# A change to a kernel

A Trainium2 kernel in Tile for eight cores. Each change is traced through the code before it is run; then its result is given, and at the end why.

## The inputs

From the reference program:

~~~python
D_MODEL = 2048
BATCH = 1
SEQ = 256
DEPTH = 1
SSM_EXPAND = 2
D_INNER = SSM_EXPAND * D_MODEL
SSM_HEAD_DIM = 64
SSM_HEADS = D_INNER // SSM_HEAD_DIM
SSM_GROUPS = 8
SSM_HEADS_PER_GROUP = SSM_HEADS // SSM_GROUPS
SSM_STATE = 128
SSM_CONV = 4
SSM_CHUNK = 256
D_XBC = D_INNER + 2 * SSM_GROUPS * SSM_STATE
ATTN_HEAD_DIM = 128
ATTN_HEADS = D_MODEL // ATTN_HEAD_DIM
D_ATTN = ATTN_HEADS * ATTN_HEAD_DIM
MOBA_BLOCK = 256
MOBA_TOPK = 3
MOBA_QCHUNK = 32
REL_BUCKETS = 32
REL_MAX_DIST = 128
D_FF = 5632
FFN_CONV = 3
EPS = 1e-6
IN_SPLITS = (D_INNER, D_XBC, SSM_HEADS, D_ATTN, D_ATTN, D_ATTN, 2 * D_MODEL)
D_IN_PROJ = sum(IN_SPLITS)
kernel_name = "hybrid_ssd_moba_convffn"
_drawn_inputs = setup_float32
def setup_float32(seed: int = 0) -> dict:
    key = jax.random.key(0)
    ks = jax.random.split(key, 24)
    f32 = jnp.float32
    def nrm(k, shape, scale):
        return jax.random.normal(k, shape, f32) * scale
    dt0 = jnp.exp(jax.random.uniform(ks[5], (DEPTH, SSM_HEADS), f32, math.log(1e-3), math.log(1e-1)))
    return {
        "x": nrm(ks[0], (BATCH, SEQ, D_MODEL), 1.0),
        "attn_norm_w": 1.0 + nrm(ks[1], (DEPTH, D_MODEL), 0.02),
        "w_in": nrm(ks[2], (DEPTH, D_MODEL, D_IN_PROJ), D_MODEL ** -0.5),
        "b_gate": nrm(ks[3], (DEPTH, 2 * D_MODEL), 0.02),
        "ssm_conv_w": nrm(ks[4], (DEPTH, SSM_CONV, D_XBC), SSM_CONV ** -0.5),
        "ssm_conv_b": nrm(ks[6], (DEPTH, D_XBC), 0.02),
        "ssm_dt_bias": dt0 + jnp.log(-jnp.expm1(-dt0)),
        "ssm_a_log": jnp.log(jax.random.uniform(ks[7], (DEPTH, SSM_HEADS), f32, 1.0, 16.0)),
        "ssm_d": 1.0 + nrm(ks[8], (DEPTH, SSM_HEADS), 0.1),
        "ssm_norm_w": 1.0 + nrm(ks[9], (DEPTH, D_INNER), 0.02),
        "q_norm_w": 1.0 + nrm(ks[10], (DEPTH, ATTN_HEAD_DIM), 0.02),
        "k_norm_w": 1.0 + nrm(ks[11], (DEPTH, ATTN_HEAD_DIM), 0.02),
        "rel_bias": nrm(ks[12], (REL_BUCKETS, ATTN_HEADS), 0.5),
        "w_ssm_out": nrm(ks[13], (DEPTH, D_INNER, D_MODEL), D_INNER ** -0.5),
        "w_attn_out": nrm(ks[14], (DEPTH, D_ATTN, D_MODEL), D_ATTN ** -0.5),
        "w_out": nrm(ks[15], (DEPTH, D_MODEL, D_MODEL), D_MODEL ** -0.5),
        "ffn_norm_w": 1.0 + nrm(ks[16], (DEPTH, D_MODEL), 0.02),
        "w_up": nrm(ks[17], (DEPTH, D_MODEL, 2 * D_FF), D_MODEL ** -0.5),
        "ffn_conv_w": nrm(ks[18], (DEPTH, FFN_CONV, 2 * D_FF), FFN_CONV ** -0.5),
        "ffn_conv_b": nrm(ks[19], (DEPTH, 2 * D_FF), 0.02),
        "w_down": nrm(ks[20], (DEPTH, D_FF, D_MODEL), D_FF ** -0.5),
    }
def setup_float32(seed=0):
    import zlib
    import numpy as np
    out = dict(_drawn_inputs(seed))
    spreads = {}
    factors = {'attn_norm_w': 3.18,
     'b_gate': 8.0,
     'ssm_conv_b': 3.889,
     'ssm_norm_w': 5.463,
     'q_norm_w': 8.0,
     'k_norm_w': 8.0,
     'ffn_norm_w': 4.356,
     'ffn_conv_b': 4.303,
     'ssm_d': 42.442}
    for name, (base, spread) in spreads.items():
        noise = np.random.default_rng([zlib.crc32(name.encode()), seed]).standard_normal(out[name].shape)
        drawn = base * np.exp(spread * noise) if base else spread * noise
        out[name] = __import__('jax').numpy.asarray(drawn.astype(out[name].dtype))
    for name, factor in factors.items():
        out[name] = (out[name] * factor).astype(out[name].dtype)
    return out
def setup_inputs():
    return {k: jnp.asarray(v).astype(jnp.bfloat16) for k, v in setup_float32(0).items()}
~~~

## The kernel

This version passes the check below. Parts that the changes do not touch are left out, as marked.

~~~python
import math
import ml_dtypes
import numpy as np
import concourse.bass as bass
from concourse import mybir
AX = ("core_a", "core_b", "hbm")
F32 = mybir.dt.float32
BF = mybir.dt.bfloat16
ACT = mybir.ActivationFunctionType
ALU = mybir.AluOpType
D = 2048
S = 256
KT = 16
NEG = -1e30
EPS = 1e-6
OFF_Z, OFF_X = 0, 4096
OFF_B, OFF_C = 8192, 9216
OFF_DT = 10240
OFF_Q = 10304
OFF_K, OFF_V = OFF_Q + 2048, OFF_Q + 4096
OFF_G = OFF_Q + 6144
GROUPS = [list(range(8))]
# ... lines 23 to 35 left out
def _bucket(dist):
    n = np.maximum(dist, 0)
    nf = np.maximum(n, 1).astype(np.float32)
    large = 16 + (np.log(nf / np.float32(16)) / np.float32(math.log(8)) * np.float32(16)).astype(np.int32)
    large = np.minimum(large, 31)
    return np.where(n < 16, n, large)
def _consts():
# ... lines 43 to 50 left out
    for h in range(8):
        for part in range(3):
            big[part * 8 + h, h * 128:(h + 1) * 128] = 1.0
    dist = 255 - np.arange(384)
    bk = _bucket(dist)
    for j in range(384):
        big[bk[j] if dist[j] >= 0 else 32, 1024 + j] = 1.0
    return bf.astype(ml_dtypes.bfloat16), big.astype(ml_dtypes.bfloat16)
def kernel(tc, ins, outs):
    nc = tc.nc
    V, A, P, T, SY = nc.vector, nc.scalar, nc.gpsimd, nc.tensor, nc.sync
# ... lines 62 to 66 left out
    def cols(w, off, n, stride):
        return w[0][:, bass.ds(ps_ * stride + off, n)].rearrange("(k p) n -> p k n", p=128)
    from contextlib import ExitStack
    with ExitStack() as root:
        root.enter_context(tc.manual_schedule(engines={mybir.EngineType.PE, mybir.EngineType.Activation, mybir.EngineType.DVE, mybir.EngineType.Pool, mybir.EngineType.SP}))
        const = root.enter_context(tc.tile_pool(name="const", bufs=1))
        wts = root.enter_context(tc.tile_pool(name="wts", bufs=1))
        exch = root.enter_context(tc.tile_pool(name="exch", bufs=1))
        keep = root.enter_context(tc.tile_pool(name="keep", bufs=1))
        dram = root.enter_context(tc.tile_pool(name="dram", bufs=1, space=bass.MemoryType.DRAM))
        pmm = root.enter_context(tc.tile_pool(name="pmm", bufs=4, space=bass.MemoryType.PSUM))
        paux = root.enter_context(tc.tile_pool(name="paux", bufs=4, space=bass.MemoryType.PSUM))
        def mm_ps(name):
            return pmm.tile([128, 512], F32, tag="mm", name=name)
        def aux_ps(name, dt=F32):
            return paux.tile([128, 512 if dt == F32 else 1024], dt, tag="aux", name=name)
        ph1 = ExitStack()
        p1 = ph1.enter_context(tc.tile_pool(name="p1", bufs=1))
        p0 = ph1.enter_context(tc.tile_pool(name="p0", bufs=1))
        wz = p1.tile([128, 256], BF, name="wz")
        V.memset(wz[:], 0.0)
        pw = paux.tile([128, 512], F32, tag="aux", name="ps_warm")
        for _ in range(14):
            T.matmul(pw[:, 0:256], lhsT=wz[:, 0:128], rhs=wz[:], start=True, stop=True)
        dum = p1.tile([128, 1], BF, name="dum")
        chain = []
        def after(inst, dep, why):
            tc.add_manual_dep(inst.ins, dep.ins.name, mybir.DependencyInfo(mybir.DependencyClass.Sync, mybir.DependencyReason.DATA), reason=why)
        def wdma(dst, src, depth=3):
            d = SY.dma_start(out=dst, in_=src)
            if len(chain) >= depth:
                after(d, chain[-depth], "bounded weight prefetch depth")
            chain.append(d)
            return d
        cbf = const.tile([128, 512], BF, name="cbf")
        ident, triu, ones, tmask = cbf[:, 0:128], cbf[:, 128:256], cbf[:, 256:384], cbf[:, 128:512]
        x = p0.tile([128, 2, D], BF, name="x", offset=0)
        xin = ins["x"][0].rearrange("(t p) n -> p t n", p=128)
        v1 = const.tile([16, 128], BF, name="v1")
# ... lines 106 to 113 left out
        va = const.tile([6, 5, 128], BF, name="va")
        dtb = const.tile([128, 2, 8], BF, name="dtb")
        cw = ins["ssm_conv_w"][0]
        cb_ = ins["ssm_conv_b"][0]
        vc = const.tile([8, 128], BF, name="vc")
        qkb = const.tile([128, 2, 128], BF, name="qkb")
        tab = const.tile([64, 2], BF, name="tab")
        cbig = const.tile([128, 1408], BF, name="cbig")
        P.memset(cbig[32:64, 0:1024], 0.0)
        P.memset(cbig[64:128, 0:1024], 0.0)
        dcol = const.tile([128, 4], BF, name="dcol")
        sel, oh = cbig[:, 0:1024], cbig[0:64, 1024:1408]
        vg = const.tile([6, 128], BF, name="vg")
        xsl = p1.tile([128, 2, 256], BF, name="xsl")
        vb = const.tile([11, 4, 128], BF, name="vb")
# ... lines 129 to 164 left out
        def sdma(n):
            with nc.allow_non_contiguous_dma(reason="few tiny vectors"):
                for _ in range(min(n, len(smalls_))):
                    d, sr = smalls_.pop(0)
                    SY.dma_start(out=d, in_=sr)
        w_in = ins["w_in"]
        def wt(off, shape, name, dt=BF):
            return wts.tile(shape, dt, name=name, offset=off)
        w_dt = const.tile([128, KT, 8], BF, name="w_dt")
# ... lines 174 to 178 left out
        w_k = wt(49152, [128, KT, 256], "w_k")
        w_v = wt(57344, [128, KT, 256], "w_v")
        w_g = wt(65536, [128, 2, KT, 256], "w_g")
        for q in range(4):
            if q == 0:
                for i in range(2):
                    SY.dma_start(out=w_xs[:, 2 * i:2 * i + 2, :], in_=cols(w_in, OFF_X, 512, 512)[:, 2 * i:2 * i + 2, :])
            else:
                wdma(w_xs[:, 4 * q:4 * q + 4, :], cols(w_in, OFF_X, 512, 512)[:, 4 * q:4 * q + 4, :])
            if q == 1:
# ... lines 189 to 200 left out
        wdma(w_c[:], cols(w_in, OFF_C, 128, 128))
        for w_, off in ((w_q, OFF_Q), (w_k, OFF_K), (w_v, OFF_V)):
            for q in range(2):
                wdma(w_[:, 8 * q:8 * q + 8, :], cols(w_in, off, 256, 256)[:, 8 * q:8 * q + 8, :])
# ... lines 205 to 209 left out
        xpad = p1.tile([128, 2, 4, 256], BF, name="xpad")
        onec = const.tile([128, 1], F32, name="onec")
        V.memset(onec[:], 1.0)
        mhalf = const.tile([128, 1], F32, name="mhalf")
        V.memset(mhalf[:], -0.5)
        spl = p1.tile([128, 2, 128], BF, name="spl")
        P.memset(spl[:], 0.0)
        P.memset(xpad[:], 0.0)
        def rsqrt(dst, src, n):
            P.tensor_tensor(dst, src, mhalf[:].to_broadcast([128, n]), ALU.pow)
        def hilo(dst, src):
            V.tensor_copy(dst[:, 0, :], src)
            V.tensor_tensor(dst[:, 1, :], src, dst[:, 0, :], ALU.subtract)
        def bcast(ps, hl, i):
            for part in range(2):
                T.matmul(ps, lhsT=hl[:, part, i:i + 1].to_broadcast([128, 128]), rhs=ident, start=(part == 0), stop=(part == 1))
        anw = const.tile([128, 16], F32, name="anw")
        ssq = p1.tile([128, 2, 2], F32, name="ssq")
        rx = p1.tile([128, 2], F32, name="rx")
        junk = p0.tile([128, 2, 1024], BF, name="junk", offset=8192)
        hT = p1.tile([128, KT, S], BF, name="hT")
        def x_T(g):
            pt = aux_ps(f"ps_xT{g}", BF)
            pt = pt[:, 0:512].rearrange("p (k n) -> p k n", k=2)
            for t in range(2):
                for j in range(2):
                    T.transpose(pt[:, j, t * 128:(t + 1) * 128], x[:, t, (2 * g + j) * 128:(2 * g + j + 1) * 128], ident)
            if g == 0:
                ps1 = aux_ps("ps_v1", BF)
                T.transpose(ps1[:, 0:16], v1[:], ident[0:16, 0:16])
                V.tensor_copy(anw[:], ps1[:, 0:16])
            for j in range(2):
                k = 2 * g + j
                if g % 2 == 1:
                    A.activation(hT[:, k, :], pt[:, j, :], ACT.Copy, scale=anw[:, k:k + 1])
                else:
                    V.tensor_scalar(hT[:, k, :], pt[:, j, :], anw[:, k:k + 1], None, ALU.mult)
        pxs = [mm_ps(f"ps_xs{j}") for j in range(4)]
        def xs_part(k0, k1):
            for j in range(4):
                for k in range(k0, k1):
                    T.matmul(pxs[j][:, 0:S], lhsT=w_xs[:, k, j * 128:(j + 1) * 128], rhs=hT[:, k, :], start=(k == 0), stop=(k == KT - 1))
        def xs_quarter(q):
            xs_part(4 * q, 4 * q + 4)
# ... lines 254 to 270 left out
        rbx = p1.tile([128, S], F32, name="rbx")
        rxh = p1.tile([128, 2, 2], BF, name="rxh")
        hilo(rxh, rx[:])
        e1s = exch.tile([128, 8, 4, S], BF, name="e1s", offset=0)
        e1a = exch.tile([128, 8, 2, S], BF, name="e1a", offset=16384)
        ctx1 = tc.collective(replica_groups=GROUPS, shared_outs=[e1s[:], e1a[:]], sems=2)
        cc = ctx1.__enter__()
        xsT = p1.tile([128, 4, S], BF, name="xsT")
        bcT = p1.tile([128, 2, S], BF, name="bcT")
        vav = const.tile([128, 40], F32, name="vav")
        cvw = lambda k, j: vav[:, 8 * k + j:8 * k + j + 1]
        cvb = lambda j: vav[:, 32 + j:33 + j]
        def proj(w, ps):
            for k in range(KT):
                T.matmul(ps, lhsT=w(k), rhs=hT[:, k, :], start=(k == 0), stop=(k == KT - 1))
        def conv_a(ps):
            u0 = p1.tile([128, S], F32, tag="u0", name="u0", bufs=4)
            V.tensor_tensor(u0[:], ps, rbx[:], ALU.mult)
            return u0
        def conv_b(j, u0):
            acc = p1.tile([128, S], F32, tag="acc", name="acc", bufs=4)
            A.activation(acc[:], u0[:], ACT.Identity, bias=cvb(j), scale=cvw(3, j))
            return acc
        def conv_c(j, u0, acc):
            for sh in (1, 2, 3):
                V.scalar_tensor_tensor(acc[:, sh:S], u0[:, 0:S - sh], cvw(3 - sh, j), acc[:, sh:S], ALU.mult, ALU.add)
# ... lines 297 to 303 left out
        for k in range(5):
            T.transpose(pva[:, 8 * k:8 * k + 6], va[:, k, :], ident[0:6, 0:6])
        V.tensor_copy(vav[:].rearrange("p (k j) -> p k j", k=5)[:, :, 0:6], pva[:, 0:40].rearrange("p (k j) -> p k j", k=5)[:, :, 0:6])
        pdt = aux_ps("ps_dt")
# ... lines 308 to 310 left out
        def conv_pair(js, us, accs, shs=(1, 2, 3)):
            for sh in shs:
                for j, u0, acc in zip(js, us, accs):
                    V.scalar_tensor_tensor(acc[:, sh:S], u0[:, 0:S - sh], cvw(3 - sh, j), acc[:, sh:S], ALU.mult, ALU.add)
        u = [None] * 6
        ac = [None] * 6
        dtr = p1.tile([128, 2, 8], F32, name="dtr")
        dt = p1.tile([128, 2, 8], F32, name="dt")
        dte = p1.tile([128, 2, 8], F32, name="dte")
        dtA = p1.tile([128, 2, 8], F32, name="dtA")
        aneg = p1.tile([128, 8], F32, name="aneg")
# ... lines 322 to 335 left out
        rx2 = p1.tile([128, 2], F32, name="rx2")
        acs = p1.tile([128, 2, 8], F32, name="acs")
        nacs = p1.tile([128, 2, 8], F32, name="nacs")
        res = p1.tile([128, 2, 8], F32, name="res")
        dtp = p1.tile([128, 2, 24], BF, name="dtp")
        def split3(dst, src):
            P.tensor_copy(dst[:, :, 0:8], src[:])
            P.tensor_tensor(res[:], src[:], dst[:, :, 0:8], ALU.subtract)
            P.tensor_copy(dst[:, :, 8:16], res[:])
            P.tensor_tensor(res[:], res[:], dst[:, :, 8:16], ALU.subtract)
            P.tensor_copy(dst[:, :, 16:24], res[:])
        tabb = const.tile([64, 2, 128], BF, name="tabb")
# ... lines 348 to 350 left out
        def small_acs():
            pac = aux_ps("ps_acs")
            T.matmul(pac[:, 0:24], lhsT=triu, rhs=dtp[:, 0, :], start=True, stop=True)
            T.matmul(pac[:, 24:48], lhsT=ones, rhs=dtp[:, 0, :], start=True, stop=False)
            T.matmul(pac[:, 24:48], lhsT=triu, rhs=dtp[:, 1, :], start=False, stop=True)
            V.tensor_reduce(acs[:], pac[:, 0:48].rearrange("p (t a h) -> p t h a", t=2, a=3), mybir.AxisListType.X, ALU.add)
            P.tensor_scalar(nacs[:], acs[:], -1.0, None, ALU.mult)
            split3(spl, acs)
        splT = p1.tile([128, S], BF, name="splT")
        def small_spl():
            psp = aux_ps("ps_spl", BF)
            for t in range(2):
                T.transpose(psp[:, 128 * t:128 * t + 128], spl[:, t, :], ident)
            V.tensor_copy(splT[:], psp[:, 0:S])
        def small_x(t):
            pxx = aux_ps(f"ps_X{t}", BF)
            for j in range(4):
                T.transpose(pxx[:, j * 128:(j + 1) * 128], xsT[:, j, t * 128:(t + 1) * 128], ident)
            for j in range(4):
                dst = xpad[:, t, j, :].rearrange("p (q e) -> p q e", q=4)[:, 0::3, :]
                src = pxx[:, j * 128:(j + 1) * 128].rearrange("p (q e) -> p q e", q=2)
                V.tensor_tensor(dst, src, dt[:, t, 2 * j:2 * j + 2].unsqueeze(2).to_broadcast([128, 2, 64]), ALU.mult)
        cbt = p1.tile([128, 384], BF, name="cbt")
        def small_cb():
            pcb = aux_ps("ps_cb")
            T.matmul(pcb[:, 0:256], lhsT=bcT[:, 0, 0:128], rhs=bcT[:, 1, :], start=True, stop=True)
            T.matmul(pcb[:, 256:384], lhsT=bcT[:, 0, 128:256], rhs=bcT[:, 1, 128:256], start=True, stop=True)
            V.tensor_tensor(cbt[:], pcb[:, 0:384], tmask, ALU.mult)
        tz = p1.tile([128, 2, 384], BF, name="tz")
        tzd = dram.tile([2, 128 * 384], BF, name="tzd")
        bt = p1.tile([128, 2, 256], BF, name="bt")
        nrw = const.tile([128, 8], F32, name="nrw")
        dcf = const.tile([128, 4], F32, name="dcf")
        wbc = const.tile([128, 2, 128], F32, name="wbc")
        nrmw = lambda j: nrw[:, j:j + 1]
        def small_tz():
            for h in range(2):
                ptz = aux_ps(f"ps_tz{h}")
                T.matmul(ptz[:, 0:384], lhsT=tabb[:, h, :], rhs=oh, start=True, stop=True)
                A.activation(tz[:, h, :], ptz[:, 0:384], ACT.Copy)
        def tz_dma():
            for h in range(2):
                P.dma_start(out=tzd[h].rearrange("(p n) -> p n", p=128), in_=tz[:, h, :])
            for h in range(2):
                P.dma_start(out=bt[:, h, :], in_=tzd[h, 127:127 + 128 * 383].rearrange("(p r) -> p r", r=383)[:, 0:256])
        def small_vc():
            pvc = aux_ps("ps_vc", BF)
            T.transpose(pvc[:, 0:4], vc[0:4, :], ident[0:4, 0:4])
            V.tensor_copy(nrw[:, 0:4], pvc[:, 0:4])
            V.tensor_copy(dcf[:], dcol[:])
            V.tensor_scalar(wbc[:, 0, :], qkb[:, 0, :], 128.0 ** -0.5, None, ALU.mult)
            V.tensor_copy(wbc[:, 1, :], qkb[:, 1, :])
        yz = p0.tile([128, 4, S], F32, name="yz", offset=6144)
        ex = p0.tile([128, 8, 384], BF, name="ex", offset=0)
        mx = p0.tile([128, 8, 384], BF, name="mx", offset=10240)
        def decay(h):
            pa = aux_ps(f"ps_al{h}")
            T.matmul(pa[:, 0:256], lhsT=sel[:, h * 128:(h + 1) * 128], rhs=splT[:], start=True, stop=True)
            dm = p1.tile([128, 384], F32, tag="dm", name="dm", bufs=2)
            for t, (a, b) in enumerate(((0, 256), (256, 384))):
                src = pa[:, 0:256] if t == 0 else pa[:, 128:256]
                if h in (1, 4):
                    A.activation(dm[:, a:b], src, ACT.Relu, bias=acs[:, t, h:h + 1], scale=-1.0)
                else:
                    V.tensor_scalar(dm[:, a:b], src, nacs[:, t, h:h + 1], 0.0, ALU.add, ALU.min)
            A.activation(ex[:, h, :], dm[:], ACT.Exp, scale=-1.0 if h in (1, 4) else 1.0)
        def decay_m(h):
            eng = P if h in (5, 7) else V
            eng.tensor_tensor(mx[:, h, :], ex[:, h, :], cbt[:], ALU.mult)
        qs = p1.tile([128, 2, 4], F32, name="qs")
        sqj = p1.tile([128, 128], BF, name="sqj")
        qn = [p1.tile([128, 4, 128], F32, name=f"qn{t}") for t in range(2)]
        qhl = [p1.tile([128, 2, 4, 128], BF, name=f"qhl{t}") for t in range(2)]
        qkT = p1.tile([128, 2, 4, S], BF, name="qkT")
        vtok = p1.tile([128, 2, 256], BF, name="vtok")
        pqk = [None, None]
        def tokproj(t, w, ps, k0=0, k1=KT):
            for k in range(k0, k1):
                T.matmul(ps, lhsT=hT[:, k, t * 128:(t + 1) * 128], rhs=w[:, k, :], start=(k == 0), stop=(k == KT - 1))
        def qk_sq(t, h):
            A.activation(sqj[:], pqk[t][:, h * 128:(h + 1) * 128], ACT.Square, accum_out=qs[:, t, h:h + 1])
        qr = p1.tile([128, 2, 4], F32, name="qr")
        def qk_pow(t):
            V.tensor_scalar(qs[:, t, :], qs[:, t, :], rx2[:, t:t + 1], EPS, ALU.mult, ALU.add)
            rsqrt(qr[:, t, :], qs[:, t, :], 4)
        def qk_apply(t):
            V.tensor_scalar(qr[:, t, :], qr[:, t, :], rx[:, t:t + 1], None, ALU.mult)
            for h in range(4):
                V.scalar_tensor_tensor(qn[t][:, h, :], pqk[t][:, h * 128:(h + 1) * 128], qr[:, t, h:h + 1], wbc[:, h // 2, :], ALU.mult, ALU.mult)
            A.activation(qhl[t][:, 0], qn[t][:], ACT.Copy)
        def qk_lo(t, eng=V):
            eng.tensor_tensor(qhl[t][:, 1], qn[t][:], qhl[t][:, 0], ALU.subtract)
        def qk_T(t):
            ptq = aux_ps(f"ps_qT{t}", BF).rearrange("p (a h n) -> p a h n", a=2, h=4)
            for a in range(2):
                for h in range(4):
                    T.transpose(ptq[:, a, h, :], qhl[t][:, a, h, :], ident)
            for a in range(2):
                dst = qkT[:, a, :, t * 128:(t + 1) * 128]
                if t == 1 and a == 0:
                    A.activation(dst, ptq[:, a], ACT.Copy)
                else:
                    V.tensor_copy(dst, ptq[:, a])
        ysq = p1.tile([128, 4, S], BF, name="ysq")
        yg = p1.tile([128, 4, S], BF, name="yg")
        def ssm_y(j):
            py = aux_ps(f"ps_y{j}")
            for q in range(2):
                h = 2 * j + q
                T.matmul(py[:, 0:256], lhsT=xpad[:, 0, j, q * 128:(q + 1) * 128], rhs=mx[:, h, 0:256], start=(q == 0), stop=False)
                T.matmul(py[:, 128:256], lhsT=xpad[:, 1, j, q * 128:(q + 1) * 128], rhs=mx[:, h, 256:384], start=False, stop=(q == 1))
            V.scalar_tensor_tensor(yz[:, j, :], xsT[:, j, :], dcf[:, j:j + 1], py[:, 0:256], ALU.mult, ALU.add)
        def ssm_y2(j):
            V.tensor_tensor(yz[:, j, :], yz[:, j, :], sz[:, j, :], ALU.mult)
            A.activation(ysq[:, j, :], yz[:, j, :], ACT.Square)
        sz = p1.tile([128, 4, S], BF, name="sz")
        pz = [mm_ps(f"ps_z{j}") for j in range(4)]
        def z_quarter(q):
            for j in range(4):
                for k in range(4 * q, 4 * q + 4):
                    T.matmul(pz[j][:, 0:S], lhsT=w_z[:, k, j * 128:(j + 1) * 128], rhs=hT[:, k, :], start=(k == 0), stop=(k == KT - 1))
        def proj_part(w, ps, k0, k1):
            for k in range(k0, k1):
                T.matmul(ps, lhsT=w[:, k, :], rhs=hT[:, k, :], start=(k == 0), stop=(k == KT - 1))
# ... lines 475 to 491 left out
        pb_ = mm_ps("ps_b")
        proj_part(w_b, pb_[:, 0:S], 0, 8)
        decay(0)
        decay(1)
        proj_part(w_b, pb_[:, 0:S], 8, 16)
        u[4] = conv_a(pb_[:, 0:S])
        ac[4] = conv_b(4, u[4])
        decay(2)
        decay(3)
        pc_ = mm_ps("ps_c")
        proj_part(w_c, pc_[:, 0:S], 0, 8)
        decay(4)
        decay(5)
        proj_part(w_c, pc_[:, 0:S], 8, 16)
        u[5] = conv_a(pc_[:, 0:S])
        ac[5] = conv_b(5, u[5])
        decay(6)
        decay(7)
        conv_pair((4, 5), u[4:6], ac[4:6])
        for j in range(2):
            A.activation(bcT[:, j, :], ac[4 + j][:], ACT.Silu)
        for j in range(4):
            A.activation(sz[:, j, :], yz[:, j, :], ACT.Silu)
        pqk[0] = mm_ps("ps_qk0")
        tokproj(0, w_q, pqk[0][:, 0:256])
        tokproj(0, w_k, pqk[0][:, 256:512])
        pqk[1] = mm_ps("ps_qk1")
        tokproj(1, w_q, pqk[1][:, 0:256], 0, 12)
        small_cb()
        small_vc()
        for h in range(8):
            decay_m(h)
        for h in range(4):
            qk_sq(0, h)
        qk_pow(0)
        tokproj(1, w_q, pqk[1][:, 0:256], 12, 16)
        tokproj(1, w_k, pqk[1][:, 256:512], 0, 8)
        for j in range(4):
            ssm_y(j)
            if j >= 1:
                ssm_y2(j - 1)
        ssm_y2(3)
        tokproj(1, w_k, pqk[1][:, 256:512], 8, 16)
        for h in range(4):
            qk_sq(1, h)
        pv = mm_ps("ps_v")
        tokproj(0, w_v, pv[:, 0:256], 0, 8)
        pyn = aux_ps("ps_yn")
        for t in range(2):
            for j in range(4):
                T.matmul(pyn[:, t:t + 1], lhsT=ysq[:, j, t * 128:(t + 1) * 128], rhs=ones[:, 0:1], start=(j == 0), stop=(j == 3))
        ryc = p1.tile([128, 2], F32, name="ryc")
        V.tensor_scalar(ryc[:], pyn[:, 0:2], 1.0 / 512, EPS, ALU.mult, ALU.add)
        rsqrt(ryc[:], ryc[:], 2)
        tokproj(0, w_v, pv[:, 0:256], 8, 16)
        qk_pow(1)
        qk_apply(0)
        ryh = p1.tile([128, 2, 2], BF, name="ryh")
        hilo(ryh, ryc[:])
        qk_apply(1)
        qk_lo(0)
        tokproj(1, w_v, pv[:, 256:512])
        pry = aux_ps("ps_ry")
        for t in range(2):
            bcast(pry[:, t * 128:(t + 1) * 128], ryh, t)
        qk_lo(1, P)
        for j in range(4):
            last_yg = V.scalar_tensor_tensor(yg[:, j, :], yz[:, j, :], nrmw(j), pry[:, 0:S], ALU.mult, ALU.mult)
        inc_s = cc.remote_dma_broadcast_einops(e1s[:], yg[:], remote_sem=cc.sems[0], repeat="R p m f -> S p R m f")
        for t in range(2):
            A.activation(vtok[:, t, :], pv[:, 256 * t:256 * t + 256], ACT.Copy, scale=rx[:, t:t + 1])
        w_so = wt(0, [128, 32, 256], "w_so")
        w_ao = wt(16384, [128, 16, 256], "w_ao")
        w_o = wt(24576, [128, 16, 256], "w_o")
        w_u1 = wt(32768, [128, 16, 768], "w_u1")
        w_u2 = wt(75776, [128, 16, 384], "w_u2")
        w_u0 = wt(88064, [128, 16, 256], "w_u0")
        kpn = lambda w: w[0].rearrange("(k p) n -> p k n", p=128)
        for q in range(4):
            wdma(w_so[:, 8 * q:8 * q + 8, :], kpn(ins["w_ssm_out"])[:, 8 * q:8 * q + 8, :])
        d_ao, d_o = kpn(ins["w_attn_out"]), kpn(ins["w_out"])
        wdma(w_ao[:, 0:8, :], d_ao[:, 0:8, :])
        after(wdma(w_ao[:, 8:16, :], d_ao[:, 8:16, :]), last_yg, "the exchange goes first")
        wdma(w_o[:, 0:8, :], d_o[:, 0:8, :])
        w_up = ins["w_up"]
        ucol = lambda off, n: w_up[0][:, bass.ds(ps_ * 704 + off, n)].rearrange("(k p) n -> p k n", p=128)
        up_chunks = [(w_o[:, 8:16, :], d_o[:, 8:16, :])]
        for q in range(2):
            up_chunks.append((w_u0[:, 8 * q:8 * q + 8, :], ucol(5632, 256)[:, 8 * q:8 * q + 8, :]))
        for q in range(2):
            up_chunks.append((w_u1[:, 8 * q:8 * q + 8, 0:320], ucol(0, 320)[:, 8 * q:8 * q + 8, :]))
        for q in range(4):
            up_chunks.append((w_u1[:, 4 * q:4 * q + 4, 320:768], ucol(5632 + 256, 448)[:, 4 * q:4 * q + 4, :]))
        for q in range(4):
            up_chunks.append((w_u2[:, 4 * q:4 * q + 4, :], ucol(320, 384)[:, 4 * q:4 * q + 4, :]))
        def up_load(n, gate_inst=None, depth=2):
            for i in range(n):
                d_ = wdma(*up_chunks.pop(0), depth=depth)
                if i == 0 and gate_inst is not None:
                    after(d_, gate_inst, "the exchange goes first")
        gate = keep.tile([128, 2, 2, S], BF, name="gate")
        hbg = const.tile([128, 4], F32, name="hbg")
        fnc = const.tile([128, 2], F32, name="fnc")
        fnw = lambda j: fnc[:, j:j + 1]
        def small_vg():
            pvg = aux_ps("ps_vg", BF)
            T.transpose(pvg[:, 0:6], vg[:], ident[0:6, 0:6])
            A.activation(hbg[:], pvg[:, 0:4], ACT.Copy, scale=0.5)
            A.activation(fnc[:], pvg[:, 4:6], ACT.Copy)
        def gate_part(ps, b, m, k0, k1):
            for k in range(k0, k1):
                T.matmul(ps[:, 0:S], lhsT=w_g[:, b, k, m * 128:(m + 1) * 128], rhs=hT[:, k, :], start=(k == 0), stop=(k == KT - 1))
        def gate_mm(b, m):
            ps = mm_ps(f"ps_g{b}{m}")
            proj(lambda k: w_g[:, b, k, m * 128:(m + 1) * 128], ps[:, 0:S])
            return ps
        def gate_post(b, m, ps):
            gr = p1.tile([128, S], F32, tag="u0", name="gr", bufs=4)
            V.tensor_tensor(gr[:], ps[:, 0:S], rbx[:], ALU.mult)
            A.activation(gr[:], gr[:], ACT.Tanh, bias=hbg[:, 2 * b + m:2 * b + m + 1], scale=0.5)
            P.tensor_scalar(gate[:, b, m, :], gr[:], 0.5, 0.5, ALU.mult, ALU.add)
        ao = p1.tile([128, 2, S], BF, name="ao")
        segs = ((0, 128, 0, 128), (128, 384, 128, 256))
        sc = [None, None]
        prs = [None, None]
        prT = [None, None]
        def scores(h):
            sc[h] = aux_ps(f"ps_sc{h}")
            qh, kh = qkT[:, 0, h, :], qkT[:, 0, 2 + h, :]
            ql, kl = qkT[:, 1, h, :], qkT[:, 1, 2 + h, :]
            for (o0, o1, q0, k1) in segs:
                T.matmul(sc[h][:, o0:o1], lhsT=qh[:, q0:q0 + 128], rhs=kh[:, 0:k1], start=True, stop=False)
                T.matmul(sc[h][:, o0:o1], lhsT=qh[:, q0:q0 + 128], rhs=kl[:, 0:k1], start=False, stop=False)
                T.matmul(sc[h][:, o0:o1], lhsT=ql[:, q0:q0 + 128], rhs=kh[:, 0:k1], start=False, stop=False)
                T.matmul(sc[h][:, o0:o1], lhsT=ident, rhs=bt[:, h, 256 - k1:256], start=False, stop=True)
        def softmax(h):
            pr = p1.tile([128, 384], BF, tag="pr", name="pr", bufs=2)
            st = p1.tile([128, 6], F32, tag="st", name="st", bufs=2)
            for t, (a, b) in enumerate(((0, 128), (128, 384))):
                V.tensor_reduce(st[:, t:t + 1], sc[h][:, a:b], mybir.AxisListType.X, ALU.max, negate=True)
                A.activation(pr[:, a:b], sc[h][:, a:b], ACT.Exp, bias=st[:, t:t + 1], accum_out=st[:, 2 + t:3 + t])
            prs[h] = (pr, st)
        def softmax2(h):
            pr, st = prs[h]
            V.reciprocal(st[:, 4:6], st[:, 2:4])
            for t, (a, b) in enumerate(((0, 128), (128, 384))):
                V.tensor_scalar(pr[:, a:b], pr[:, a:b], st[:, 4 + t:5 + t], None, ALU.mult)
        def probs_T(h):
            pr = prs[h][0]
            ppt = aux_ps(f"ps_pT{h}", BF)
            for b in range(3):
                T.transpose(ppt[:, b * 128:(b + 1) * 128], pr[:, b * 128:(b + 1) * 128], ident)
            prT[h] = p1.tile([128, 384], BF, tag="prT", name="prT", bufs=2)
            V.tensor_copy(prT[h][:], ppt[:, 0:384])
        def attn_out(h):
            po = aux_ps(f"ps_o{h}")
            T.matmul(po[:, 0:256], lhsT=vtok[:, 0, h * 128:(h + 1) * 128], rhs=prT[h][:, 0:256], start=True, stop=False)
            T.matmul(po[:, 128:256], lhsT=vtok[:, 1, h * 128:(h + 1) * 128], rhs=prT[h][:, 256:384], start=False, stop=True)
            return A.activation(ao[:, h, :], po[:, 0:256], ACT.Copy)
        HV = 128
        NA = 160
        half = lambda hf: slice(hf * HV, hf * HV + HV)
        pop = {}
        def out_ssm(hf, m, k0=0, k1=32):
            if k0 == 0:
                pop[hf, m] = mm_ps(f"ps_op{hf}{m}")
            for k in range(k0, k1):
                T.matmul(pop[hf, m][:, 0:128], lhsT=w_so[:, k, m * 128:(m + 1) * 128], rhs=e1s[:, k // 4, k % 4, half(hf)], start=(k == 0), stop=(k == 31))
        xres = keep.tile([128, 2, S], F32, name="xres")
        vbv = const.tile([128, 64], F32, name="vbv")
        fcw = lambda k, j: vbv[:, 16 * k + j:16 * k + j + 1]
        fcb = lambda j: vbv[:, 48 + j:49 + j]
        def small_late():
            pxr = aux_ps("ps_xr", BF)
            for m in range(2):
                for t in range(2):
                    T.transpose(pxr[:, m * 256 + t * 128:m * 256 + t * 128 + 128], xsl[:, t, m * 128:(m + 1) * 128], ident)
            A.activation(xres[:], pxr[:, 0:512].rearrange("p (m n) -> p m n", m=2), ACT.Copy)
            pvb = aux_ps("ps_vb", BF)
            for k in range(4):
                T.transpose(pvb[:, 16 * k:16 * k + 11], vb[:, k, :], ident[0:11, 0:11])
            A.activation(vbv[:].rearrange("p (k j) -> p k j", k=4)[:, :, 0:11], pvb[:, 0:64].rearrange("p (k j) -> p k j", k=4)[:, :, 0:11], ACT.Copy)
        small_vg()
        small_late()
        g00 = mm_ps("ps_g00")
        gate_part(g00, 0, 0, 0, 10)
        qk_T(0)
        qk_T(1)
        gate_part(g00, 0, 0, 10, KT)
        gate_post(0, 0, g00)
        scores(0)
        softmax(0)
        scores(1)
        softmax(1)
        softmax2(0)
        softmax2(1)
        g01 = gate_mm(0, 1)
        g10 = gate_mm(1, 0)
        probs_T(0)
        probs_T(1)
        g11 = mm_ps("ps_g11")
        for k in range(8):
            T.matmul(g11[:, 0:S], lhsT=w_g[:, 1, k, 128:256], rhs=hT[:, k, :], start=(k == 0), stop=False)
        attn_out(0)
        last_ao = attn_out(1)
        inc_a = cc.remote_dma_broadcast_einops(e1a[:], ao[:], remote_sem=cc.sems[1], repeat="R p m f -> S p R m f")
        up_load(3, last_ao)
        for k in range(8, KT):
            T.matmul(g11[:, 0:S], lhsT=w_g[:, 1, k, 128:256], rhs=hT[:, k, :], start=False, stop=(k == KT - 1))
        gate_post(0, 1, g01)
        gate_post(1, 0, g10)
        gate_post(1, 1, g11)
        cc.wait_inc(cc.sems[0], inc_s, acquire=[e1s[:]])
        out_ssm(0, 0)
        out_ssm(0, 1)
        cc.wait_inc(cc.sems[1], inc_a, acquire=[e1a[:]])
        ctx1.__exit__(None, None, None)
        ph1.close()
        p2 = root.enter_context(tc.tile_pool(name="p2", bufs=1, reuse_waits="tile"))
        e2 = [p2.tile([128, 8, 2, HV], BF, name=f"e2{i}") for i in range(2)]
        e3 = [[p2.tile([128, 8, HV], BF, name=f"e3{i}{m}") for m in range(2)] for i in range(2)]
        e3s = [p2.tile([128, 8, 2], BF, name=f"e3s{i}") for i in range(2)]
        ctx2 = tc.collective(replica_groups=GROUPS, shared_outs=[e2[0][:], e2[1][:], e3[0][0][:], e3[0][1][:], e3[1][0][:], e3[1][1][:], e3s[0][:], e3s[1][:]], sems=8)
        cc = ctx2.__enter__()
        ypay = [p2.tile([128, 2, HV], BF, name=f"ypay{i}") for i in range(2)]
        hpay = [p2.tile([128, 2, HV], BF, name=f"hpay{i}") for i in range(2)]
        spay = [p2.tile([128, 2], BF, name=f"spay{i}") for i in range(2)]
        x1 = keep.tile([128, 2, S], F32, name="x1")
        x1h = p2.tile([128, 2, 2, S], BF, name="x1h")
        def x1_split(hf):
            P.tensor_copy(x1h[:, 0, :, half(hf)], x1[:, :, half(hf)])
            P.tensor_tensor(x1h[:, 1, :, half(hf)], x1[:, :, half(hf)], x1h[:, 0, :, half(hf)], ALU.subtract)
        HB = "R p m f -> S p R m f"
        sqx = p2.tile([128, 2, S], BF, name="sqx")
        def out_attn(hf):
            for m in range(2):
                for k in range(16):
                    T.matmul(pop[hf, m][:, 128:256], lhsT=w_ao[:, k, m * 128:(m + 1) * 128], rhs=e1a[:, k // 2, k % 2, half(hf)], start=(k == 0), stop=(k == 15))
                t1 = p2.tile([128, HV], F32, tag="t1", name="t1", bufs=2)
                t2 = p2.tile([128, HV], F32, tag="t2", name="t2", bufs=2)
                V.tensor_tensor(t1[:], pop[hf, m][:, 0:128], gate[:, 0, m, half(hf)], ALU.mult)
                V.tensor_tensor(t2[:], pop[hf, m][:, 128:256], gate[:, 1, m, half(hf)], ALU.mult)
                last = V.tensor_tensor(ypay[hf][:, m, :], t1[:], t2[:], ALU.add)
            inc = cc.remote_dma_broadcast_einops(e2[hf][:], ypay[hf][:], remote_sem=cc.sems[hf], repeat=HB)
            up_load(2 if hf == 0 else 3, last)
            cc.wait_inc(cc.sems[hf], inc, acquire=[e2[hf][:]])
        def out_w(hf):
            for m in range(2):
                ps = aux_ps(f"ps_wo{hf}{m}")
                for k in range(16):
                    T.matmul(ps[:, 0:128], lhsT=w_o[:, k, m * 128:(m + 1) * 128], rhs=e2[hf][:, k // 2, k % 2, :], start=(k == 0), stop=(k == 15))
                V.tensor_tensor(x1[:, m, half(hf)], ps[:, 0:128], xres[:, m, half(hf)], ALU.add)
                last_h = V.tensor_scalar(hpay[hf][:, m, :], x1[:, m, half(hf)], fnw(m), None, ALU.mult)
                A.activation(sqx[:, m, half(hf)], x1[:, m, half(hf)], ACT.Square)
                inc = cc.remote_dma_broadcast_einops(e3[hf][m][:], hpay[hf][:, m, :], remote_sem=cc.sems[4 + 2 * hf + m], repeat="R p f -> S p R f")
                if m == 1:
                    up_load(2 if hf == 0 else 3, last_h)
                cc.wait_inc(cc.sems[4 + 2 * hf + m], inc, acquire=[e3[hf][m][:]])
            return last_h
        def out_stat(hf):
            pq = aux_ps(f"ps_sx{hf}")
            for m in range(2):
                T.matmul(pq[:, 0:1], lhsT=sqx[:, m, half(hf)], rhs=ones[:, 0:1], start=(m == 0), stop=(m == 1))
            V.tensor_copy(spay[hf][:, 0:1], pq[:, 0:1])
            V.tensor_tensor(spay[hf][:, 1:2], pq[:, 0:1], spay[hf][:, 0:1], ALU.subtract)
            inc = cc.remote_dma_broadcast_einops(e3s[hf][:], spay[hf][:], remote_sem=cc.sems[2 + hf], repeat="R p f -> S p R f")
            cc.wait_inc(cc.sems[2 + hf], inc, acquire=[e3s[hf][:]])
        rb = p2.tile([128, S], F32, name="rb")
        ssx = p2.tile([128, 2], F32, name="ssx")
        rbh = [p2.tile([128, 2, 1], BF, name=f"rbh{i}") for i in range(2)]
        def out_r(hf):
            c = ssx[:, hf:hf + 1]
            V.tensor_reduce(c, e3s[hf][:], mybir.AxisListType.XY, ALU.add)
            V.tensor_scalar(c, c, 1.0 / D, EPS, ALU.mult, ALU.add)
            rsqrt(c, c, 1)
            hilo(rbh[hf], c)
        def out_rb(hf):
            prb = aux_ps(f"ps_rb{hf}")
            bcast(prb[:, 0:128], rbh[hf], 0)
            A.activation(rb[:, half(hf)], prb[:, 0:128], ACT.Copy)
        out_attn(0)
        out_ssm(1, 0)
        out_ssm(1, 1, 0, 20)
        out_w(0)
        out_ssm(1, 1, 20, 32)
        out_stat(0)
        x1_split(0)
        out_attn(1)
        e4 = [[exch.tile([128, 8, 3, HV], BF, name=f"e4{i}{p}", offset=12288 * i + 6144 * p) for p in range(2)] for i in range(2)]
        e5 = p2.tile([128, 8, 256], BF, name="e5")
        e5a = p2.tile([128, 8, NA], BF, name="e5a")
        e5b = p2.tile([128, 8, 256 - NA], BF, name="e5b")
        apay = [[p2.tile([128, 3, HV], BF, name=f"apay{i}{p}") for p in range(2)] for i in range(2)]
        for i in range(2):
            P.memset(apay[i][0][64:128, 2, :], 0.0)
        pb = p2.tile([128, 11, S + 2], F32, name="pb")
        P.memset(pb[:, :, 0:2], 0.0)
        JO = (0, 6, 1, 7, 5, 8, 9, 10, 2, 3, 4)
        PIECE = {0: (0, 0), 1: (0, 1), 5: (0, 2), 2: (1, 0), 3: (1, 1), 4: (1, 2)}
        sg = {}
        upv = {}
        def up_mm(hf, i, mid=None):
            j = JO[i]
            ps = mm_ps(f"ps_u{hf}_{j}") if i % 2 == 0 else aux_ps(f"ps_u{hf}_{j}")
            for i_, k in enumerate(list(range(0, KT, 2)) + list(range(1, KT, 2))):
                if i_ == 14 and mid is not None:
                    mid()
                if j in (6, 7):
                    lw = w_u0[:, k, (j - 6) * 128:(j - 5) * 128]
                elif j in (2, 3, 4):
                    lw = w_u2[:, k, (j - 2) * 128:(j - 1) * 128]
                else:
                    o_ = {0: 0, 1: 128, 5: 256, 8: 384, 9: 512, 10: 640}[j]
                    lw = w_u1[:, k, o_:o_ + 128]
                T.matmul(ps[:, 0:HV], lhsT=lw, rhs=e3[hf][k % 2][:, k // 2, :], start=(i_ == 0), stop=(i_ == KT - 1))
            return ps
        def up_post(hf, i, ps):
            j = JO[i]
            o = 2 + hf * HV
            V.tensor_tensor(pb[:, j, o:o + HV], ps[:, 0:HV], rb[:, hf * HV:hf * HV + HV], ALU.mult)
            ua = p2.tile([128, HV], F32, tag="ua", name="ua", bufs=14)
            A.activation(ua[:], pb[:, j, o:o + HV], ACT.Identity, bias=fcb(j), scale=fcw(2, j))
            if i > 4:
                return ua, None
            ub = p2.tile([128, HV], F32, tag="ub", name="ub", bufs=4)
            A.activation(ub[:], pb[:, j, o - 1:o - 1 + HV], ACT.Copy, scale=fcw(1, j))
            return ua, ub
        def up_post2(hf, i, ua):
            j = JO[i]
            o = 2 + hf * HV
            ua, ub = ua
            V.scalar_tensor_tensor(ua[:], pb[:, j, o - 2:o - 2 + HV], fcw(0, j), ua[:], ALU.mult, ALU.add)
            if ub is None:
                V.scalar_tensor_tensor(ua[:], pb[:, j, o - 1:o - 1 + HV], fcw(1, j), ua[:], ALU.mult, ALU.add)
            else:
                P.tensor_tensor(ua[:], ua[:], ub[:], ALU.add)
            if j < 5:
                g = p2.tile([128, HV], F32, tag="sg", name="sg", bufs=4)
                A.activation(g[:], ua[:], ACT.Silu)
                sg[hf, j] = g
                if j > 1:
                    pc, sl = PIECE[j]
                    P.tensor_tensor(apay[hf][pc][:, sl, :], g[:], upv.pop((hf, j))[:], ALU.mult)
                    if j == 4:
# ... lines 836 to 841 left out
            else:
                g = p2.tile([128, HV], F32, tag="sg", name="sg", bufs=4)
                A.activation(g[0:64, :], ua[0:64, :], ACT.Silu)
                up = p2.tile([128, HV], F32, tag="up5", name="up5", bufs=2)
                A.activation(up[0:64, :], ua[64:128, :], ACT.Copy)
                P.tensor_tensor(apay[hf][0][0:64, 2, :], g[0:64, :], up[0:64, :], ALU.mult)
                send_act(hf, 0)
        def send_act(hf, pc):
            inc = cc.remote_dma_broadcast_einops(e4[hf][pc][:], apay[hf][pc][:], remote_sem=cc.sems[2 * hf + pc], repeat=HB)
            cc.wait_inc(cc.sems[2 * hf + pc], inc, acquire=[e4[hf][pc][:]])
        pend = []
        pend2 = []
        def drain(n_keep, depth=3):
            while len(pend) > n_keep:
                hf, i, ps = pend.pop(0)
                pend2.append((hf, i, up_post(hf, i, ps)))
                while len(pend2) > depth:
                    up_post2(*pend2.pop(0))
        for i in range(3):
            pend.append((0, i, up_mm(0, i)))
        out_r(0)
        out_rb(0)
        pend.append((0, 3, up_mm(0, 3)))
        drain(2)
        last_h = out_w(1)
        w_d0 = wt(57344, [128, 6, 6, 256], "w_d0")
        w_d1 = wt(0, [128, 2, 6, 256], "w_d1")
        wdv = ins["w_down"][0].rearrange("(c r) n -> c r n", c=8)
        for dst, c0, cn in ((w_d0, 0, 6), (w_d1, 6, 2)):
            for c in range(cn):
                d_ = wdma(dst[:, c, 0:2, :], wdv[c0 + c, 0:256, :].rearrange("(j p) n -> p j n", p=128), depth=6)
                if c0 + c == 0:
                    after(d_, last_h, "keep the fabric free for the x1 exchange")
                wdma(dst[:, c, 2:5, :], wdv[c0 + c, 320:704, :].rearrange("(j p) n -> p j n", p=128), depth=6)
            wdma(dst[0:64, :, 5, :], wdv[c0:c0 + cn, 256:320, :].rearrange("c p n -> p c n"), depth=6)
            P.memset(dst[64:128, :, 5, :], 0.0)
        drain(1)
        pend.append((0, 4, up_mm(0, 4, mid=lambda: out_stat(1))))
        drain(1)
        x1_split(1)
        for i in range(5, 8):
            pend.append((0, i, up_mm(0, i)))
            drain(1)
        out_r(1)
        ctx2.__exit__(None, None, None)
        ctx3 = tc.collective(replica_groups=GROUPS, shared_outs=[e4[0][0][:], e4[0][1][:], e4[1][0][:], e4[1][1][:], e5[:], e5a[:], e5b[:]], sems=7)
        cc = ctx3.__enter__()
        for i in range(8):
            pend.append((1, i, up_mm(1, i)))
            if i == 1:
                out_rb(1)
            drain(1)
        for hf in range(2):
            for i in range(8, 11):
                pend.append((hf, i, up_mm(hf, i)))
                drain(0, 1)
        while pend2:
            up_post2(*pend2.pop(0))
        order = [(r, j) for j in (0, 1, 5, 2, 3, 4) for r in range(8)]
        outv = out[0].rearrange("p (r f) -> p r f", r=8)
        def down(hf, c0, c1, po, dst, sem):
            ts_ = half(hf)
            for m in range(2):
                a, b = max(c0, m * 128), min(c1, m * 128 + 128)
                if a < b:
                    for part in range(2):
                        T.matmul(po[:, a - c0:b - c0], lhsT=x1h[:, part, m, ts_], rhs=ident[:, a - m * 128:b - m * 128], start=(a == c0 and part == 0), stop=False)
            for n_, (r, j) in enumerate(order):
                wd = w_d0[:, r] if r < 6 else w_d1[:, r - 6]
                pc, sl = PIECE[j]
                T.matmul(po[:, 0:c1 - c0], lhsT=e4[hf][pc][:, r, sl, :], rhs=wd[:, j, c0:c1], start=False, stop=(n_ == 47))
            ob = p2.tile([128, c1 - c0], BF, name=f"ob{hf}{c0}")
            A.activation(ob[:], po[:, 0:c1 - c0], ACT.Copy)
            inc = cc.remote_dma_broadcast_einops(dst[:], ob[:], remote_sem=cc.sems[sem], repeat="R p f -> S p R f")
            cc.wait_inc(cc.sems[sem], inc, acquire=[dst[:]])
            with nc.allow_non_contiguous_dma(reason="column pieces of the output"):
                SY.dma_start(out=outv[ts_, :, c0:c1], in_=dst[:])
        down(0, 0, 256, mm_ps("ps_dn0"), e5, 4)
        down(1, 0, NA, mm_ps("ps_dn1"), e5a, 5)
        down(1, NA, 256, mm_ps("ps_dn2"), e5b, 6)
        ctx3.__exit__(None, None, None)
~~~

## The check

Each version is built for the chip and then run in the instruction-level simulator with its race detector on. The run must end, and the outputs must be finite and agree with the reference within bounds. A version can fail by a data race, a semaphore race, a deadlock, NaN or inf, wrong values, a read of memory that it has not written, or a refusal by the build. The simulator fills memory that was never written with NaN and refuses most reads of bytes that still belong to an earlier tile. Tile gives a tile its slot at its first write; tiles of one tag take their slots in the order in which the code first writes them, while other ready work may be reordered; a deadlock over slots is found when the kernel is built.

## Change 1, to the kernel above

~~~diff
--- before.py
+++ after.py
@@ -535,7 +535,7 @@
         for h in range(4):
             qk_sq(1, h)
         pv = mm_ps("ps_v")
-        tokproj(0, w_v, pv[:, 0:256], 0, 8)
+        tokproj(0, w_v, pv[:, 0:256])
         pyn = aux_ps("ps_yn")
         for t in range(2):
             for j in range(4):
@@ -543,7 +543,6 @@
         ryc = p1.tile([128, 2], F32, name="ryc")
         V.tensor_scalar(ryc[:], pyn[:, 0:2], 1.0 / 512, EPS, ALU.mult, ALU.add)
         rsqrt(ryc[:], ryc[:], 2)
-        tokproj(0, w_v, pv[:, 0:256], 8, 16)
         qk_pow(1)
         qk_apply(0)
         ryh = p1.tile([128, 2, 2], BF, name="ryh")
@@ -580,8 +579,10 @@
             up_chunks.append((w_u0[:, 8 * q:8 * q + 8, :], ucol(5632, 256)[:, 8 * q:8 * q + 8, :]))
         for q in range(2):
             up_chunks.append((w_u1[:, 8 * q:8 * q + 8, 0:320], ucol(0, 320)[:, 8 * q:8 * q + 8, :]))
-        for q in range(4):
-            up_chunks.append((w_u1[:, 4 * q:4 * q + 4, 320:768], ucol(5632 + 256, 448)[:, 4 * q:4 * q + 4, :]))
+        for q in range(2):
+            up_chunks.append((w_u1[:, 8 * q:8 * q + 8, 512:768], ucol(5632 + 448, 256)[:, 8 * q:8 * q + 8, :]))
+        for q in range(2):
+            up_chunks.append((w_u1[:, 8 * q:8 * q + 8, 320:512], ucol(5632 + 256, 192)[:, 8 * q:8 * q + 8, :]))
         for q in range(4):
             up_chunks.append((w_u2[:, 4 * q:4 * q + 4, :], ucol(320, 384)[:, 4 * q:4 * q + 4, :]))
         def up_load(n, gate_inst=None, depth=2):
@@ -717,10 +718,9 @@
         hpay = [p2.tile([128, 2, HV], BF, name=f"hpay{i}") for i in range(2)]
         spay = [p2.tile([128, 2], BF, name=f"spay{i}") for i in range(2)]
         x1 = keep.tile([128, 2, S], F32, name="x1")
-        x1h = p2.tile([128, 2, 2, S], BF, name="x1h")
+        x1h = p2.tile([128, 2, S], BF, name="x1h")
         def x1_split(hf):
-            P.tensor_copy(x1h[:, 0, :, half(hf)], x1[:, :, half(hf)])
-            P.tensor_tensor(x1h[:, 1, :, half(hf)], x1[:, :, half(hf)], x1h[:, 0, :, half(hf)], ALU.subtract)
+            P.tensor_copy(x1h[:, :, half(hf)], x1[:, :, half(hf)])
         HB = "R p m f -> S p R m f"
         sqx = p2.tile([128, 2, S], BF, name="sqx")
         def out_attn(hf):
@@ -786,7 +786,7 @@
             P.memset(apay[i][0][64:128, 2, :], 0.0)
         pb = p2.tile([128, 11, S + 2], F32, name="pb")
         P.memset(pb[:, :, 0:2], 0.0)
-        JO = (0, 6, 1, 7, 5, 8, 9, 10, 2, 3, 4)
+        JO = (0, 6, 1, 7, 9, 10, 5, 8, 2, 3, 4)
         PIECE = {0: (0, 0), 1: (0, 1), 5: (0, 2), 2: (1, 0), 3: (1, 1), 4: (1, 2)}
         sg = {}
         upv = {}
@@ -888,9 +888,9 @@
         cc = ctx3.__enter__()
         for i in range(8):
             pend.append((1, i, up_mm(1, i)))
-            if i == 1:
+            if i == 2:
                 out_rb(1)
-            drain(1)
+            drain(2 if i == 1 else 1)
         for hf in range(2):
             for i in range(8, 11):
                 pend.append((hf, i, up_mm(hf, i)))
@@ -904,8 +904,7 @@
             for m in range(2):
                 a, b = max(c0, m * 128), min(c1, m * 128 + 128)
                 if a < b:
-                    for part in range(2):
-                        T.matmul(po[:, a - c0:b - c0], lhsT=x1h[:, part, m, ts_], rhs=ident[:, a - m * 128:b - m * 128], start=(a == c0 and part == 0), stop=False)
+                    T.matmul(po[:, a - c0:b - c0], lhsT=x1h[:, m, ts_], rhs=ident[:, a - m * 128:b - m * 128], start=(a == c0), stop=False)
             for n_, (r, j) in enumerate(order):
                 wd = w_d0[:, r] if r < 6 else w_d1[:, r - 6]
                 pc, sl = PIECE[j]
~~~

### Trace

1. The hunks, in order.
   - (a) `tokproj(0, w_v, pv[:, 0:256])` runs all 16 k before `pyn`. The later 8..16 call goes. PSUM `ps_v`, tag "mm".
   - (b) The four `w_u1` chunks of columns 320:768 become two of 512:768 and two of 320:512, each 8 k deep.
   - (c) `x1h` shrinks to [128, 2, S], and `x1_split` keeps only the bf16 copy on `P`.
   - (d) `JO` becomes (0, 6, 1, 7, 9, 10, 5, 8, 2, 3, 4). It steers `up_mm`, `up_post`, `up_post2`, tags "ua", "ub", "sg", `upv` and the sends.
   - (e) In the second-half loop `out_rb(1)` moves from i = 1 to i = 2, and the drain at i = 1 keeps 2.
   - (f) `down` issues one residual matmul per m instead of two.

2. Hunk (a). The flags are `start=(k == 0), stop=(k == KT - 1)`, so k = 0 opens the group, k = 8 accumulates and k = 15 closes it. `pv` has its first write at the same place, so the "mm" order is unchanged. Between the two old calls only `pyn` matmuls stood on `T`, in a different tag and so in a different bank. The second group, `pv[:, 256:512]`, starts after the first has closed. Its `first_mm` clears bits, not data, as the Trainium skill's PSUM page states, so columns 0:256 survive. Nothing is lost here.

3. Hunk (b), columns. Before, `w_u1` column 320 + c held w_up column 5632 + 256 + c. Column 512 is c = 192, so its source is 5632 + 448, which is the new text. Columns 320:512 take 192 from 5632 + 256. Together they cover 320..767, and k 0..7 and 8..15 are both loaded. Source and destination shapes are [128, 8, 256] and [128, 8, 192].

4. Hunk (b), count. The list has 1 + 2 + 2 + 2 + 2 + 4 = 13 chunks, and the `up_load` calls take 3 + 2 + 2 + 3 + 3 = 13. After `out_attn(1)` ten are issued, indices 0..9, so all of `w_u0` and `w_u1` is written in program order before the first `up_mm`. The three remaining `w_u2` chunks are issued in `out_w(1)`, and j = 2, 3, 4 stay at i = 8..10. Does j = 9 at i = 4 read an unloaded column? It reads 512:640, from index 5 or 6, so no.

5. Hunk (c). `x1h[:, :, half(hf)]` and `x1[:, :, half(hf)]` are both [128, 2, 128] in SBUF, which GpSimd may read and write. `x1_split(0)` and `x1_split(1)` write both halves, before `down` reads `x1h[:, m, ts_]`, a [128, 128] bf16 operand. The only other user of `x1h` is `down`. The dropped low part costs about 2^-9 of x1 relative, and the result passes through the bf16 tile `ob` anyway, so the added error is of the order of the output rounding.

6. Hunk (f). For c0 = 0, m = 0 has a = 0 and starts. m = 1 has a = 128 and does not start, writing columns whose bits the first one cleared, so it overwrites. For c1 = 160, m = 1 writes 128:160 in the same way. For c0 = 160, m = 0 gives a = 160, b = 128 and is skipped; m = 1 gives a = 160 = c0 and starts. The 48 following matmuls accumulate, and n_ = 47 stops. Every column is seeded once.

7. Hunk (d), pairing. `up_mm` and `up_post` index weights, `fcw`, `fcb` and `pb` by j, so permuting i leaves each value the same. The gates 0, 1 still precede 6, 7 in the old places. `upv.pop((hf, j))` for j = 2, 3, 4 needs 8, 9, 10 first; these are at i = 7, 4, 5, before 8..10. The fill of `upv` is in left-out lines of `up_post2`; the shown key (hf, j) is not a function of i. Piece 0 is sent in the j = 5 branch, at i = 6 after 0, 6, 1, 7, and slots 0 and 1 should then be filled.

8. Does `send_act` bind the right `cc`? It uses the name at call time and must run under ctx3. The last first-half drain, at i = 7, moves (0, 6) into `pend2`, and depth 3 releases up to (0, 3). Formerly j = 5 was (0, 4), released at the first drain after `ctx3.__enter__()`. Now it is (0, 6), released when (1, 1) enters, at i = 2 of the second loop. That is inside ctx3, and semaphores 0..3 still serve one send each.

9. Hunk (e). Entering with pend = [(0, 7)]: i = 0 drains (0, 7). At i = 1 pend is [(1, 0), (1, 1)] and `drain(2)` pops none. At i = 2 `out_rb(1)` writes `rb[:, 128:256]`, then `drain(1)` pops (1, 0) and (1, 1). No second-half `up_post` reads `rb` before that write. Live PSUM: (1, 0) and (1, 2) in "mm", (1, 1) and `ps_rb1` in "aux", within four each.

10. Tag "ub", bufs 4: i ≤ 4 still gives five per half, and with `pend2` depth 3 at most four are open. "sg" keeps its order 0, 1, 5 and then 2, 3, 4.

11. Tag "ua", bufs 14: does the longer hold of j = 9 and 10 starve it? Allocations are 1..8, 9..16, then 17..19 and 20..22. Held at allocation 19 (first half, j = 4), if `upv` holds them: 9 and 10 of the first half, three of the second, and (0, 9) itself. That is six, plus the new one, well under 14. A strict rotation would give number 19 the slot of number 5 (j = 9), freed only by `up_post2` of (0, 9), which is issued after it; that would be a cycle. Slots come from a free pool of released tiles, though, not a fixed rotation, and eight are free there. At allocation 20 the first half's j = 10, three of the second half and (0, 10) are held, again with room.

12. History columns: (1, i) reads `pb[:, j, 128:130]`, written by `up_post(0, i)` earlier with the same j. The tails at i = 8..10 run hf = 0 before hf = 1, so the order holds.

13. Weighing. No hunk leaves a read without its writer, changes a semaphore count or breaks a PSUM group. The riskiest access is the first write of the nineteenth "ua" tile while `upv` still holds the moved j = 9 tile; slot choice from the free pool closes it, with a deadlock at build as the remaining risk. The lost low half of x1 is a small rounding change. The forecast is that the version should pass.

Verdict before the run: it passes the check (chance of passing: 79 in 100).

### Result

The version passed the check.

## Why change 1 passed

A near version read memory that it had not written, or went out of bounds:

~~~text
concourse.bass_interp.WorkerFailure: Worker process crashed during simulation: 1 (exit code 1), 4 (exit code 1), 5 (exit code 1), 6 (exit code 1), 8 (exit code 1)
Worker 1 raised RuntimeError: Attempt to read data for sbuf tensor rb_1235 (id: 140) accessed memory that's potentially conflicting with
- gr_1016 (line 610, id: 113)
(The other workers' errors are in this exception's `raised`, and on stderr.)
~~~

From that version to this one:

~~~diff
--- before.py
+++ after.py
@@ -891,5 +891,5 @@
             if i == 2:
                 out_rb(1)
-            drain(1)
+            drain(2 if i == 1 else 1)
         for hf in range(2):
             for i in range(8, 11):
~~~

The place that could break most easily is the first second-half read of `rb`. `up_post(1, i, ps)` multiplies by `rb[:, hf * HV:hf * HV + HV]`, columns 128:256, and only `out_rb(1)` writes those columns. The change moves `out_rb(1)` from i = 1 to i = 2.

The loop is entered with pend = [(0, 7)]. Trip 0 pops (0, 7). `drain(2 if i == 1 else 1)` then keeps (1, 0) and (1, 1) on trip 1. On trip 2 `out_rb(1)` is written first, and `drain(1)` then pops both.

The near version had plain `drain(1)`. On trip 1 it popped (1, 0), so `up_post(1, 0)` was written before any write of `rb[:, 128:256]`. A dependency needs a writer earlier in the code, so nothing could make that read wait. `rb` lies in `p2`, opened after `ph1.close()`, and its bytes last belonged to `gr`. The message refuses a read of `rb_1235` over `gr_1016`. It names no reading instruction; that this is the multiply of (1, 0) is likely, from the code.

The deciding rule comes from the code and the stated check: a read must follow its writer in the code. Before the change `out_rb(1)` at i = 1 stood ahead of that trip's drain.

On a chip. No chip run of this version is shown, and a pass in the simulator leaves that open.

The trace in hindsight. The forecast was right. Step 9 decided it: it ran trips 0 to 2, found that `drain(2)` pops none on trip 1, and placed the write of `rb[:, 128:256]` before (1, 0) and (1, 1) are popped. The near version confirms that this was the sensitive line, although step 13 ranked the "ua" slots as riskier. Step 7 rested partly on the left-out fill of `upv`, and step 11 on the guess "if `upv` holds them". The pass settles that no slot deadlock arises at "ua" and that dropping the low part of x1 stays within the bounds in the simulator.

To carry over. When a producer call is moved to a later trip of a software-pipelined loop, run the pending list by hand and check that every drain popping a consumer of those columns still comes after the producer in the code.
